# A change to a kernel

A Trainium2 kernel in raw Bass. Each change is traced through the code before it is run; then its result is given, and at the end why.

## The inputs

From the reference program:

~~~python
D_MODEL = 1024
BATCH = 1
SEQ = 1024
DEPTH = 1
DEC_BATCH = 8
DEC_SEQ = 1
PAST_LEN = 2048
PAGE_SIZE = 128
MLA_HEADS = 8
QK_NOPE = 64
QK_ROPE = 32
QK_HEAD = QK_NOPE + QK_ROPE
V_HEAD = 64
Q_LORA = 256
KV_LORA = 256
ROPE_THETA = 10000.0
Q_BLOCK = 128
MLA_SCALE = QK_HEAD ** -0.5
C_CONV = 512
CONV_W = 31
MEM_TOKENS = 256
MEM_HEADS = 4
MEM_HD = 128
MEM_W = MEM_HEADS * MEM_HD
MEM_SCALE = MEM_HD ** -0.5
N_BRANCH = 3
IN_COLS = Q_LORA + KV_LORA + QK_ROPE + 2 * C_CONV + MEM_W + N_BRANCH * D_MODEL
N_EXPERTS = 64
TOP_K = 8
D_EXPERT = 256
D_SHARED = 256
ROUTED_SCALE = 2.5
MOE_BLOCK = 128
EPS = 1e-6
kernel_name = 'mla_conformer_memory_moe_decode_step'
~~~

The reference program's inputs, by name, type and shape:

~~~text
x_prompt: float32 [1, 1024, 1024]
x_sample: float32 [8, 1, 1024]
mem_prompt: float32 [1, 256, 1024]
cache_latent: float32 [1, 160, 128, 256]
cache_krope: float32 [1, 160, 128, 32]
state_conv: float32 [1, 8, 30, 512]
cache_mem_k: float32 [1, 8, 256, 4, 128]
cache_mem_v: float32 [1, 8, 256, 4, 128]
page_table: int32 [8, 16]
g_attn_norm: float32 [1, 1024]
w_in: float32 [1, 1024, 5152]
g_q_lora: float32 [1, 256]
w_uq: float32 [1, 256, 768]
g_q_mla: float32 [1, 96]
g_kv_lora: float32 [1, 256]
w_uk: float32 [1, 256, 8, 64]
w_uv: float32 [1, 256, 8, 64]
g_k_mla: float32 [1, 96]
w_o_mla: float32 [1, 512, 1024]
w_dw: float32 [1, 31, 512]
b_dw: float32 [1, 512]
g_conv_ln: float32 [1, 512]
b_conv_ln: float32 [1, 512]
w_conv_out: float32 [1, 512, 1024]
g_mem_norm: float32 [1, 1024]
w_mem_kv: float32 [1, 1024, 1024]
g_q_mem: float32 [1, 128]
g_k_mem: float32 [1, 128]
w_o_mem: float32 [1, 512, 1024]
w_out: float32 [1, 1024, 1024]
g_ffn_norm: float32 [1, 1024]
w_router: float32 [1, 1024, 64]
b_router: float32 [1, 64]
w_e_gate: float32 [1, 64, 1024, 256]
w_e_up: float32 [1, 64, 1024, 256]
w_e_down: float32 [1, 64, 256, 1024]
w_s_gate: float32 [1, 1024, 256]
w_s_up: float32 [1, 1024, 256]
w_s_down: float32 [1, 256, 1024]
~~~

## The kernel

This version passes the check below. Parts that the changes do not touch are left out, as marked.

~~~python
from contextlib import ExitStack
import numpy as np
import concourse.bass as bass
from concourse import mybir
F32 = mybir.dt.float32
BF16 = mybir.dt.bfloat16
I32 = mybir.dt.int32
ALU = mybir.AluOpType
ACT = mybir.ActivationFunctionType
AX = mybir.AxisListType
P = 128
D = 1024
KD = D // P
SEQ = 1024
NT = SEQ // P
DB = 8
TOK = SEQ + DB
# ... lines 18 to 22 left out
KC = CC // P
CW = 31
HIST = CW - 1
# ... lines 26 to 30 left out
NPAGE = PAST // PAGE
NPHYS = DB * NPAGE + (DB * NPAGE + 3) // 4
NE, TOPK, DE = 64, 8, 256
# ... lines 34 to 39 left out
SC_MEM = MHD ** -0.5
def spread(ap, n, at=1):
    v = ap.unsqueeze(at)
    shape = list(v.shape)
    shape[at] = n
    return v.broadcast_to(shape)
class Core:
    def __init__(self, nc):
        self.nc = nc
        self.stack = ExitStack()
# ... lines 50 to 58 left out
    def sb(self, name, shape, dt=F32):
        return self.stack.enter_context(self.nc.sbuf_tensor(name, shape, dt))
    def ps(self, name, cols=512, dt=F32):
        return self.stack.enter_context(self.nc.psum_tensor(name, [P, cols], dt))
    def sem(self, name):
        self.sems.append(self.nc.alloc_semaphore(name))
        return self.sems[-1]
    def start_at_one(self, engine, sems, names):
        for name in names.split():
            engine.sem_inc(sems[name], 1)
# ... lines 69 to 73 left out
        cleared = c.sem("buffers_cleared")
# ... lines 75 to 99 left out
        pT = c.ps("mem_pT", 1024)
        pK = c.ps("mem_pK")
        pV = c.ps("mem_pV")
        x_in, w_in, g_in, next_in = c.sem("mem_x_in"), c.sem("mem_w_in"), c.sem("mem_g_in"), c.sem("mem_next_in")
        squares, mean, rsq = c.sem("mem_squares"), c.sem("mem_mean"), c.sem("mem_rsq")
        h_ready, hT_psum, hT_ready, kv_psum = c.sem("mem_h_ready"), c.sem("mem_hT_psum"), c.sem("mem_hT_ready"), c.sem("mem_kv_psum")
# ... lines 106 to 190 left out
class Steps:
    def __init__(self, sem, t, per):
        self.sem, self.base, self.per, self.n = sem, t * per, per, 0
    def mark(self, instruction):
        instruction.then_inc(self.sem, 1)
        self.n += 1
    def wait(self, engine):
        engine.wait_ge(self.sem, self.base + self.n)
    def end(self):
        assert self.n == self.per, (self.n, self.per)
# ... lines 201 to 228 left out
        mask = c.sb("mask", [P, SEQ])
# ... lines 230 to 246 left out
        pT = c.ps("pT", 1024)
# ... lines 248 to 260 left out
        S = {n: c.sem("t_" + n) for n in names}
        LOOPS = range(0, NT - 2, 2)
        VS = 16
# ... lines 264 to 382 left out
                    v.tensor_scalar(h[:, :], x[:, :], r1[:, 0:1], None, ALU.mult).then_inc(S["h_ready"], 1)
# ... lines 384 to 452 left out
                        v.sem_inc(S["passed"], 1)
# ... lines 454 to 581 left out
def stage_conv(nc, a, o, keep):
    GROUPS = ((0, 512), (512, 512), (SEQ, DB))
# ... lines 584 to 598 left out
        last = c.sb("last_rows", [HIST, CC])
# ... lines 600 to 602 left out
        pU, pG, pM = c.ps("pU", 1024), c.ps("pG", 1024), c.ps("pM", 1024)
        pX, pT = c.ps("pX"), c.ps("pTc")
        w_in = [c.sem(f"c_w_in{i}") for i in range(KC)]
        S = {n: c.sem("c_" + n) for n in """small_in state_in cleared u_psum sig_ready glu_ready taps_psum taps_ready
            state_psum state_ready tap conv_s mean_psum mean_ready centred squares var_psum sqrt_ready recip normed
            conv_ready last_psum last_ready stored state_moved""".split()}
# ... lines 609 to 722 left out
def stage_sample(nc, a, o, keep):
    LC = LORA + 1
    NG = NPAGE // 4
    JH = NPAGE * NHEAD
    MJ = MT // P
    with Core(nc) as c:
# ... lines 729 to 732 left out
        table = c.sb("pages", [1, DB * NPAGE], I32)
# ... lines 734 to 758 left out
        half = c.sb("half", [P, JH])
        rk = c.sb("rk", [P, NPAGE, NHEAD])
# ... lines 761 to 776 left out
        pT = c.ps("pTs", 1024)
        pK = [c.ps("pKs0"), c.ps("pKs1")]
        pS, pX, pC, pR = c.ps("pSs"), c.ps("pXs"), c.ps("pCs"), c.ps("pRs")
        S = {n: c.sem("s_" + n) for n in """w_in table_in set_v set_a set_p set_d cleared kr_sq rot_v rot_ready krT_psum krT_ready
            cT_psum cT_ready kn_psum sq_ready ss_ready s_psum n_ready r_ready s_ready sT_psum m1_ready m1T_psum m2_ready
            mb_psum centred p_ready ctx_psum den ctx_ready ctxT_psum ctxT_ready mkT_psum mkT_ready ms_psum
            ms_ready used mo_ready end_psum end_v new_in passed passed_p""".split()}
# ... lines 784 to 786 left out
        with c.block() as block:
# ... lines 788 to 840 left out
                def take(b, g):
                    act.wait_ge(S["cT_psum"], NG * b + g + 1)
                    if g >= 2:
                        act.wait_ge(S["kn_psum"], NPAGE * b + 4 * (g - 1))
                    else:
                        act.wait_ge(S["s_psum"], 1 + b)
                    act.activation(cT[g % 2][:, :, :, :], pT[:, :].rearrange("p (n k q) -> p n k q", n=4, k=KL), ACT.Copy).then_inc(S["cT_ready"], 1)
# ... lines 848 to 968 left out
            def _(pe):
                I = keep.ident
                pe.wait_ge(S["w_in"], 48)
                for half_ in range(2):
                    pe.wait_ge(S["set_a"], half_)
                    for h in range(4):
                        for k in range(KL):
                            at = (h * KL + k) * P
# ... lines 977 to 983 left out
                for i in range(4):
                    for h in range(NHEAD):
                        at = (i * NHEAD + h) * DB
# ... lines 987 to 991 left out
                for k in range(KL):
                    for h in range(NHEAD):
                        at = (k * NHEAD + h) * DB
# ... lines 995 to 997 left out
                def turn(p, g):
                    for i in range(4):
                        for k in range(KL):
                            mm = pe.transpose(pT[:, (i * KL + k) * P:(i * KL + k + 1) * P], lat[p][:, 4 * g + i, k * P:(k + 1) * P], I[:, :])
                    mm.then_inc(S["cT_psum"], 1)
# ... lines 1003 to 1067 left out
                    pe.sem_inc(S["passed"], 1)
# ... lines 1069 to 1086 left out
def stage_merge(nc, a, keep):
    GROUPS = tuple((i * (TOK // 3), TOK // 3) for i in range(3))
    NU = 3 * len(GROUPS)
    with Core(nc) as c:
        wg = [c.sb(f"w_gate{p}", [P, 3, KD, P]) for p in range(2)]
# ... lines 1092 to 1095 left out
        pG = [c.ps(f"pGate{i}") for i in range(3)]
        pY = [c.ps(f"pBranch{i}") for i in range(3)]
        S = {n: c.sem("m_" + n) for n in "o_in o_sample unit_psum sig_ready unit_used gated".split()}
        w_in = [c.sem(f"m_w_in{p}") for p in range(2)]
        w_used = c.sem("m_w_used")
        with c.block() as block:
# ... lines 1102 to 1132 left out
            def _(v):
                v.sem_inc(S["unit_used"], 3)
                with v.Fori(0, KD // 2) as j:
                    for p in range(2):
                        cc = 2 * j + p
                        for u in range(NU):
                            at, n = GROUPS[u // 3]
                            merged = keep.mergedT[:, cc, at:at + n]
                            done = 2 * 3 * cc + 2 * (u // 3)
# ... lines 1142 to 1150 left out
            def _(pe):
                branch = (lambda at, n, k: oT[:, 0, k, at:at + n], lambda at, n, k: keep.convT[:, k, at:at + n], lambda at, n, k: oT[:, 1, k, at:at + n])
                with pe.Fori(0, KD // 2) as j:
                    for p in range(2):
                        pe.wait_ge(w_in[p], 96 * j + 96)
                        for u in range(NU):
                            at, n = GROUPS[u // 3]
# ... lines 1158 to 1167 left out
                        pe.wait_ge(S["unit_psum"], NU * (2 * j + p) + NU)
                        pe.sem_inc(w_used, 1)
# ... lines 1170 to 1176 stand in the diff
        w_out = c.sb("w_out", [P, KD, D])
        w_r = c.sb("w_router", [P, KD, NE])
        w_sgu = c.sb("w_sgu", [P, KD, 2 * DE])
# ... lines 1180 to 1182 left out
        before = c.sb("before", [P, P])
        ones = c.sb("ones_f", [P, P])
        valid = c.sb("valid", [P, 2])
# ... lines 1186 to 1200 left out
        mask = c.sb("chosen", [P, NE])
        wsum = c.sb("wsum", [P, 1])
        wr = c.sb("wrecip", [P, 1])
        wt = c.sb("weights", [P, NE])
        cum = c.sb("cum", [P, NE])
        rk = c.sb("rank_raw", [P, NE])
        sg = c.sb("sh_sig", [P, DE])
# ... lines 1208 to 1214 stand in the diff
        pX, pT, pD = c.ps("pXf", 1024), c.ps("pTf", 1024), c.ps("pDf", 1024)
        pR, pGU = c.ps("pRf"), c.ps("pGUf")
# ... lines 1217 to 1229 stand in the diff
                                 a["w_out"][0].rearrange("(k p) n -> p k n", p=P)[:, :, half * 512:(half + 1) * 512]).then_inc(w_out_in[half], 16)
                sp.dma_start(w_r[:, :, :], a["w_router"][0].rearrange("(k p) n -> p k n", p=P)).then_inc(S["w_in"], 16)
                sp.dma_start(w_sgu[:, :, 0:DE], a["w_s_gate"][0].rearrange("(k p) n -> p k n", p=P)).then_inc(S["w_in"], 16)
                sp.dma_start(w_sgu[:, :, DE:2 * DE], a["w_s_up"][0].rearrange("(k p) n -> p k n", p=P)).then_inc(S["w_in"], 16)
                sp.dma_start(w_sd[:, :, :], a["w_s_down"][0].rearrange("(k p) n -> p k n", p=P)).then_inc(S["w_in"], 16)
# ... lines 1235 to 1253 left out
                sp.wait_ge(S["h2_stored"], 1 + 16 * NTT)
                sp.wait_ge(S["acc_stored"], 1 + 16 * NTT)
                sp.wait_ge(S["trash_in"], 16 * 2 * (TRASH // 64))
            @block.gpsimd
            def _(pool):
# ... lines 1259 to 1270 stand in the diff
                        act.wait_ge(S["x_cleared"], 1)
                    act.activation(mT[:, :, 0:width], keep.mergedT[:, :, cols], ACT.Copy).then_inc(S["mT_ready"], 1)
# ... lines 1273 to 1291 left out
                with act.Fori(0, NT // 2 - 1) as j:
                    for p in range(2):
                        t = 2 * j + p
                        tile(t, p, bass.ds((t + 1) * P, P), P)
                tile(NT - 2, 0, slice(SEQ - P, SEQ), P)
                tile(NT - 1, 1, slice(SEQ, TOK), DB)
# ... lines 1298 to 1306 stand in the diff
                    if not first:
                        v.wait_ge(S["acc_ready"], t)
                    v.tensor_tensor(x2s[p][:, :], pX[:, :], x[:, :], ALU.add).then_inc(S["x2_ready"], 1)
                    v.wait_ge(S["squares"], t + 1)
                    v.tensor_scalar(n1[:, :], ss[:, :], 1.0 / D, EPS, ALU.mult, ALU.add).then_inc(S["mean"], 1)
# ... lines 1312 to 1314 left out
                def tile(t, p, sample=0, last=False):
                    own = Steps(S["steps"], t, VS)
# ... lines 1317 to 1319 left out
                    v.sem_inc(S["passed"], 1)
                    own.mark(v.max(out=m8[:, :], in_=bi[:, :]))
                    own.wait(v)
                    v.sem_inc(S["passed"], 1)
# ... lines 1324 to 1330 left out
                    own.wait(v)
                    own.mark(v.tensor_reduce(wsum[:, :], wt[:, :], AX.X, ALU.add))
                    own.wait(v)
                    own.mark(v.tensor_scalar(wsum[:, :], wsum[:, :], 1e-30 if sample else 0.0, None, ALU.add))
# ... lines 1335 to 1368 stand in the diff
                        tile(2 * j + p, p)
                tile(NT - 2, 0)
                v.wait_ge(S["x2_psum"], 1 + NT)
                v.wait_ge(S["x2_ready"], 1 + NT)
                v.memset(mT[:, :, :], 0.0)
# ... lines 1374 to 1386 stand in the diff
                def project(t):
                    pe.wait_ge(S["mT_ready"], t + 1)
# ... lines 1389 to 1394 left out
                def tile(t, last=False):
                    pe.wait_ge(S["h2_ready"], t + 1)
                    pe.wait_ge(S["shT_ready"], 1 + t)
                    for k in range(KD):
# ... lines 1399 to 1408 stand in the diff
                    pe.wait_ge(S["sh_ready"], 1 + 2 * t)
# ... lines 1410 to 1426 left out
                    mm.then_inc(S["down_psum"], 1)
                project(0)
                with pe.Fori(0, NT) as t:
# ... lines 1430 to 1461 stand in the diff
            return eng.value_load(keep.passes[0:1, 0:1], min_val=1, max_val=-(-TOK // CAP))
        def over_experts(eng, start, body, end=None):
            n = passes_of(eng)
            with eng.Fori(0, n) as q:
                if start:
                    start(q)
                with eng.Fori(0, NE // W - 1) as j:
                    for r in range(W):
                        body(q, j, r, False)
                for r in range(W):
                    body(q, NE // W - 1, r, True)
# ... lines 1473 to 1657 stand in the diff
    keep = Keep()
# ... lines 1659 to 1664 stand in the diff
        keep.mergedT = top.sb("mergedT", [P, KD, TOK])
        with Core(nc) as mid:
# ... lines 1667 to 1688 left out
            keep.oT_s = mid.sb("oT_s", [P, 4, DB])
# ... lines 1690 to 1697 stand in the diff
def constants():
    positions = np.arange((NPAGE + 1) * P)
    positions[PAST:] = PAST
    rates = (10000.0 ** (-np.arange(ROPE // 2, dtype=np.float32) / (ROPE // 2))).astype(np.float32)
# ... lines 1702 to 1708 stand in the diff
        sin=np.concatenate([sin, sin], 1),
# ... lines 1710 to 1719 stand in the diff
        "w_dw", "b_dw", "g_conv_ln", "b_conv_ln", "w_conv_out", "g_mem_norm", "w_mem_kv", "g_q_mem", "g_k_mem", "w_o_mem",
        "w_out", "g_ffn_norm", "w_router", "b_router", "w_e_gate", "w_e_up", "w_e_down", "w_s_gate", "w_s_up", "w_s_down"]
# ... lines 1722 to 1745 left out
~~~

## The check

Each version is built for the chip and then run in the instruction-level simulator with its race detector on. The run must end, and the outputs must be finite and agree with the reference within bounds. A version can fail by a data race, a semaphore race, a deadlock, NaN or inf, wrong values, a read of memory that it has not written, or a refusal by the build. The simulator fills memory that was never written with NaN and refuses most reads of bytes that still belong to an earlier tile.

## Change 1, to the kernel above

~~~diff
--- before.py
+++ after.py
@@ -1170,7 +1170,10 @@
 CAP = 192
 TRASH = CAP
 ROWS = TOK + TRASH
-BIG = 1.0e6
+GR = 32
+NG_E = CAP // GR
+GT = -(-(-(-TOK // GR)) // NG_E) * NG_E
+ROUND = 12582912.0
 def stage_mixer(nc, a, keep):
     NTT = NT + 1
     with Core(nc) as c:
@@ -1208,7 +1211,17 @@
         sgg = c.sb("sh_gate", [P, DE])
         sh = c.sb("sh_h", [P, DE])
         shT = c.sb("sh_hT", [P, 2, P])
-        cst = c.sb("val_consts", [P, NTT, 3])
+        tokid = c.sb("token_ids", [P, NTT])
+        ebase = c.sb("expert_base", [P, NE])
+        kth = c.sb("kth", [P, TOPK])
+        pre = [c.sb(f"prefix{i}", [P, GR + NE]) for i in range(2)]
+        posm = c.sb("chosen_place", [P, NE])
+        sel = c.sb("place_hot", [P, TOPK, NE])
+        picked = c.sb("picked", [P, TOPK, NE])
+        dest = c.sb("record_place", [P, NE])
+        dest8 = c.sb("record_place8", [P, TOPK])
+        dest_i = [c.sb(f"record_row{p}", [P, TOPK], I32) for p in range(2)]
+        rec = [c.sb(f"record{p}", [P, TOPK, 2]) for p in range(2)]
         thr = c.sb("thresholds", [1, 6])
         over = c.sb("over", [1, 6])
         cmax = c.sb("cmax", [1, 2])
@@ -1217,13 +1230,17 @@
         w_out_in = [c.sem(f"f_w_out_in{half}") for half in range(2)]
         S = {n: c.sem("f_" + n) for n in """w_in small_in set_p trash_in x_in x_cleared mT_ready x2_psum x2_ready squares
             mean rsq h2_ready h2_stored hT_psum hT_ready route_psum sc_ready steps mask_ready rank_psum tab_ready
-            sig_ready sh_ready shT_psum shT_ready down_psum acc_ready acc_stored count passed""".split()}
-        VS = 13
+            sig_ready sh_ready shT_psum shT_ready down_psum acc_ready acc_stored count passed
+            table_filled rec_ready rec_stored places""".split()}
+        VS = 8
+        VP = 15
         with c.block() as block:
             @block.sync
             def _(sp):
+                sp.dma_start(keep.table, a["k_table"]).then_inc(S["table_filled"], 16)
                 for dst, src in ((g_f[:, :], a["g_ffn_norm"][0].partition_broadcast(P)), (b_r[:, :], a["b_router"][0].partition_broadcast(P)),
-                                 (before[:, :], a["k_before"]), (valid[:, :], a["k_valid"]), (cst[:, :, :], a["k_vals"]), (thr[:, :], a["k_thresholds"])):
+                                 (before[:, :], a["k_before"]), (valid[:, :], a["k_valid"]), (thr[:, :], a["k_thresholds"]),
+                                 (tokid[:, :], a["k_tokid"]), (ebase[:, :], a["k_ebase"]), (kth[:, :], a["k_kth"])):
                     sp.dma_start(dst, src).then_inc(S["small_in"], 16)
                 for half in range(2):
                     sp.dma_start(w_out[:, :, half * 512:(half + 1) * 512],
@@ -1259,12 +1276,27 @@
                 pool.memset(ones[:, :], 1.0).then_inc(S["set_p"], 1)
                 pool.memset(zero[:, :], 0.0).then_inc(S["set_p"], 1)
                 pool.memset(cum[:, :], 0.0).then_inc(S["set_p"], 1)
-                with pool.Fori(0, NTT) as t:
+                def norm(t):
                     pool.wait_ge(S["mean"], t + 1)
                     pool.tensor_tensor(r1[:, :], n1[:, :], keep.mhalf[:, 0:1], ALU.pow).then_inc(S["rsq"], 1)
+                def record(t, p, rows):
+                    pool.wait_ge(S["rec_ready"], t + 1)
+                    pool.sem_inc(S["passed"], 1)
+                    for k in range(TOPK):
+                        pool.indirect_dma_start(out=keep.table, out_offset=bass.IndirectOffsetOnAxis(ap=dest_i[p][0:rows, k:k + 1], axis=0),
+                                                in_=rec[p][0:rows, k, :], in_offset=None).then_inc(S["rec_stored"], 16)
+                norm(0)
+                pool.wait_ge(S["table_filled"], 16)
+                with pool.Fori(0, NT // 2) as j:
+                    for p in range(2):
+                        norm(2 * j + p + 1)
+                        record(2 * j + p, p, P)
+                record(NT, 0, DB)
+                pool.wait_ge(S["rec_stored"], 1 + 128 * (NTT + 1))
             @block.scalar
             def _(act):
                 c.start_at_one(act, S, "x2_ready x2_psum tab_ready h2_stored acc_stored shT_ready count sh_ready acc_ready")
+                act.sem_inc(S["rec_stored"], 1 + 128)
                 def take_merged(t, cols, width):
                     act.wait_ge(S["x2_psum"], 1 + t)
                     if width < P:
@@ -1298,9 +1330,10 @@
                 tile(NT, 0, None, 0)
             @block.vector
             def _(v):
-                v.wait_ge(S["small_in"], 96)
+                v.wait_ge(S["small_in"], 128)
                 v.wait_ge(S["set_p"], 3)
-                v.tensor_copy(keep.vals[:, :, 0:3, :], spread(cst[:, :, :], NE, 3))
+                for buf in pre:
+                    v.memset(buf[:, 0:GR], 0.0)
                 def head(t, p, first=False):
                     v.wait_ge(S["x_in"], 16 * t + 16)
                     v.wait_ge(S["x2_psum"], 1 + t + 1)
@@ -1335,34 +1368,50 @@
                     own.wait(v)
                     own.mark(v.reciprocal(wr[:, :], wsum[:, :]))
                     own.wait(v)
-                    own.mark(v.tensor_scalar(wt[:, :], wt[:, :], wr[:, 0:1], 2.5, ALU.mult, ALU.mult))
-                    own.wait(v)
-                    for i in range(3, 6):
-                        part = keep.vals[:, t, i, :]
-                        if i < 5:
-                            own.mark(v.tensor_copy(part, wt[:, :]))
-                            own.wait(v)
-                            own.mark(v.tensor_tensor(wt[:, :], wt[:, :], part, ALU.subtract))
-                            own.wait(v)
-                        else:
-                            v.tensor_copy(part, wt[:, :]).then_inc(S["tab_ready"], 1)
+                    v.tensor_scalar(wt[:, :], wt[:, :], wr[:, 0:1], 2.5, ALU.mult, ALU.mult).then_inc(S["tab_ready"], 1)
                     v.wait_ge(S["sig_ready"], t + 1)
                     v.tensor_tensor(sgg[:, :], sg[:, :], pGU[:, 0:DE], ALU.mult).then_inc(S["sh_ready"], 1)
                     v.wait_ge(S["sh_ready"], 1 + 2 * t + 1)
                     v.tensor_tensor(sh[:, :], sgg[:, :], pGU[:, DE:2 * DE], ALU.mult).then_inc(S["sh_ready"], 1)
                     if not last:
                         head(t + 1, 1 - p)
+                    own.end()
+                    place = Steps(S["places"], t, VP)
+                    place.mark(v.tensor_copy(pre[0][:, GR:], mask[:, :]))
+                    for i in range(6):
+                        place.wait(v)
+                        place.mark(v.tensor_tensor(pre[(i + 1) % 2][:, GR:], pre[i % 2][:, GR:], pre[i % 2][:, GR - 2 ** i:GR + NE - 2 ** i], ALU.add))
+                    place.wait(v)
+                    place.mark(v.tensor_tensor(posm[:, :], pre[0][:, GR:], mask[:, :], ALU.mult))
+                    place.wait(v)
+                    v.tensor_tensor(sel[:, :, :], spread(posm[:, :], TOPK), spread(kth[:, :], NE, 2), ALU.is_equal)
                     v.wait_ge(S["rank_psum"], t + 1)
                     v.tensor_tensor(rk[:, :], pR[:, 128:128 + NE], cum[:, :], ALU.add).then_inc(S["count"], 1)
-                    v.wait_ge(S["count"], 1 + 3 * t + 1)
-                    v.tensor_tensor(cum[:, :], pR[:, 256:256 + NE], cum[:, :], ALU.add)
-                    v.scalar_tensor_tensor(rk[:, :], rk[:, :], BIG, mask[:, :], ALU.add, ALU.mult).then_inc(S["count"], 1)
-                    v.wait_ge(S["count"], 1 + 3 * t + 2)
-                    v.tensor_scalar(keep.rank[:, t, :], rk[:, :], -BIG, None, ALU.add).then_inc(S["count"], 1)
+                    v.wait_ge(S["count"], 1 + 2 * t + 1)
+                    v.tensor_tensor(cum[:, :], pR[:, 256:256 + NE], cum[:, :], ALU.add).then_inc(S["count"], 1)
+                    place.mark(v.tensor_scalar(dest[:, :], rk[:, :], 0.5 - GR / 2, 1.0 / GR, ALU.add, ALU.mult))
+                    place.wait(v)
+                    place.mark(v.tensor_scalar(dest[:, :], dest[:, :], ROUND, None, ALU.add))
+                    place.wait(v)
+                    place.mark(v.tensor_scalar(dest[:, :], dest[:, :], -ROUND, 1.0 - GR * NE * GT, ALU.add, ALU.mult))
+                    v.scalar_tensor_tensor(rk[:, :], rk[:, :], float(NE * GT), ebase[:, :], ALU.mult, ALU.add)
+                    place.wait(v)
+                    place.mark(v.tensor_tensor(dest[:, :], dest[:, :], rk[:, :], ALU.add))
+                    place.wait(v)
+                    place.mark(v.tensor_tensor(picked[:, :, :], sel[:, :, :], spread(dest[:, :], TOPK), ALU.mult))
+                    place.wait(v)
+                    place.mark(v.tensor_reduce(dest8[:, :], picked[:, :, :], AX.X, ALU.add))
+                    place.wait(v)
+                    v.wait_ge(S["rec_stored"], 1 + 128 * t)
+                    v.tensor_copy(dest_i[p][:, :], dest8[:, :])
+                    v.tensor_copy(rec[p][:, :, 0], tokid[:, t:t + 1].broadcast_to([P, TOPK]) if isinstance(t, int) else tokid[:, bass.ds(t, 1)].broadcast_to([P, TOPK]))
+                    place.mark(v.tensor_tensor(picked[:, :, :], sel[:, :, :], spread(wt[:, :], TOPK), ALU.mult))
+                    place.wait(v)
+                    v.tensor_reduce(rec[p][:, :, 1], picked[:, :, :], AX.X, ALU.add).then_inc(S["rec_ready"], 1)
+                    place.end()
                     v.wait_ge(S["down_psum"], t + 1)
                     v.wait_ge(S["acc_stored"], 1 + 16 * t)
                     v.tensor_tensor(acc[:, :], pD[:, :], x2s[p][:, :], ALU.add).then_inc(S["acc_ready"], 1)
-                    own.end()
                 head(0, 0, first=True)
                 with v.Fori(0, NT // 2 - 1) as j:
                     for p in range(2):
@@ -1374,13 +1423,13 @@
                 v.memset(x[:, :], 0.0).then_inc(S["x_cleared"], 1)
                 tile(NT - 1, 1)
                 tile(NT, 0, sample=1, last=True)
-                v.wait_ge(S["count"], 1 + 3 * NTT)
+                v.wait_ge(S["count"], 1 + 2 * NTT)
                 v.tensor_reduce(cmax[:, 0:1], cum[0:1, :], AX.X, ALU.max).then_inc(S["count"], 1)
-                v.wait_ge(S["count"], 1 + 3 * NTT + 1)
+                v.wait_ge(S["count"], 1 + 2 * NTT + 1)
                 v.tensor_scalar(over[:, :], thr[:, :], cmax[:, 0:1], None, ALU.is_lt).then_inc(S["count"], 1)
-                v.wait_ge(S["count"], 1 + 3 * NTT + 2)
+                v.wait_ge(S["count"], 1 + 2 * NTT + 2)
                 v.tensor_reduce(cmax[:, 1:2], over[:, :], AX.X, ALU.add).then_inc(S["count"], 1)
-                v.wait_ge(S["count"], 1 + 3 * NTT + 3)
+                v.wait_ge(S["count"], 1 + 2 * NTT + 3)
                 v.tensor_copy(keep.passes[:, :], cmax[:, 1:2]).then_inc(S["count"], 1)
             @block.tensor
             def _(pe):
@@ -1399,10 +1448,10 @@
                         mm = pe.transpose(pT[:, k * P:(k + 1) * P], h2[:, k * P:(k + 1) * P], keep.ident[:, :])
                     mm.then_inc(S["hT_psum"], 1)
                     pe.wait_ge(S["w_in"], 64)
-                    pe.wait_ge(S["small_in"], 96)
+                    pe.wait_ge(S["small_in"], 128)
                     pe.wait_ge(S["set_p"], 3)
                     pe.wait_ge(S["hT_ready"], t + 1)
-                    pe.wait_ge(S["count"], 1 + 3 * t)
+                    pe.wait_ge(S["count"], 1 + 2 * t)
                     for k in range(KD):
                         mm = pe.matmul(pR[:, 0:NE], hT[:, k, :], w_r[:, k, :], start=k == 0, stop=k == KD - 1)
                     mm.then_inc(S["route_psum"], 1)
@@ -1430,32 +1479,34 @@
                     tile(t)
                 tile(NT, last=True)
 def stage_experts(nc, a, o, keep):
-    NTT = NT + 1
     CB = CAP - P
+    CQ = D // 4
     W = 4
-    Y0 = 8
+    Y0 = 3 * W
     with Core(nc) as c:
-        wgu = [c.sb(f"we_gu{p}", [P, KD, 2 * DE]) for p in range(2)]
-        wd = [c.sb(f"we_d{p}", [P, 2, D]) for p in range(2)]
-        xg = [c.sb(f"xg{p}", [P, 2, D]) for p in range(2)]
+        wg = [c.sb(f"we_g{p}", [P, KD, DE]) for p in range(W)]
+        wu = [c.sb(f"we_u{p}", [P, KD, DE]) for p in range(W)]
+        wd = [c.sb(f"we_d{p}", [P, 2, D]) for p in range(W)]
+        xg = [c.sb(f"xg{p}", [P, NG_E, CQ]) for p in range(2)]
         xT = [c.sb(f"xT{p}", [P, KD, CAP]) for p in range(2)]
         yb = [c.sb(f"yb{p}", [P, 2, D]) for p in range(2)]
-        slots = c.sb("slots", [P, CAP])
-        trash = c.sb("trash", [P, 2])
-        hot = c.sb("hot", [P, NTT, CAP], BF16)
-        row = c.sb("row", [P, 2, 6])
-        idxf = c.sb("idxf", [P, 2])
-        idx = [c.sb(f"idx{i}", [P, 2], I32) for i in range(W)]
-        wc = [c.sb(f"wc{i}", [P, 2]) for i in range(W)]
-        sg = c.sb("sg", [P, 2, CAP])
-        gs = c.sb("gs", [P, 2, CAP])
-        h = c.sb("h_e", [P, 2, CAP])
-        pT = [c.ps(f"pTe{i}") for i in range(2)]
+        tab = c.sb("slot_table", [GR, NE, NG_E, 2])
+        rows4 = c.sb("quarter_rows", [P, NE, NG_E], I32)
+        rows1 = c.sb("slot_rows", [P, NE, 2], I32)
+        share = c.sb("slot_weights", [P, NE, 2])
+        gi = [c.sb(f"gather_rows{r}", [P, NG_E], I32) for r in range(W)]
+        si = [c.sb(f"add_rows{r}", [P, 2], I32) for r in range(W)]
+        wc = [c.sb(f"wc{r}", [P, 2]) for r in range(W)]
+        sg = [c.sb(f"silu{p}", [P, 2, CAP]) for p in range(2)]
+        h = [c.sb(f"h_e{p}", [P, 2, CAP]) for p in range(2)]
+        pG = [c.ps(f"pGe{p}") for p in range(2)]
+        pU = [c.ps(f"pUe{p}") for p in range(2)]
         pY = [c.ps(f"pYe{i}") for i in range(2)]
-        pG, pU, pI = c.ps("pGe"), c.ps("pUe"), c.ps("pIe")
-        S = {n: c.sem("e_" + n) for n in """const_in cleared hot_ready tbl_psum steps idx_ready xT_psum xT_ready gu_psum
-            sig_ready gate_ready h_ready y_psum y_vec y_act passed copied slots_moved rows_added""".split()}
-        w_in = [c.sem(f"e_w_in{p}") for p in range(2)]
+        pZ = c.ps("pZe")
+        S = {n: c.sem("e_" + n) for n in """table_in rows_ready gi_ready si_ready g_psum u_psum silu_ready h_ready xT_ready y_psum y_act y_vec
+            rows_added passed copied""".split()}
+        gu_in = [c.sem(f"e_gu_in{p}") for p in range(W)]
+        d_in = [c.sem(f"e_d_in{p}") for p in range(W)]
         x_in = [c.sem(f"e_x_in{p}") for p in range(2)]
         added = [c.sem(f"e_added{g}") for g in range(2)]
         def passes_of(eng):
@@ -1473,185 +1524,175 @@
                 if end:
                     end(q)
             return n
+        n_of = (P, CB)
+        quarter = keep.h_dram.rearrange("t (a n) -> (t a) n", a=4)
         with c.block() as block:
             @block.sync
             def _(sp):
-                sp.dma_start(slots[:, :], a["k_slots"]).then_inc(S["const_in"], 16)
-                sp.dma_start(trash[:, :], a["k_trash"]).then_inc(S["const_in"], 16)
+                def table(q):
+                    sp.wait_ge(S["y_psum"], Y0 + 3 * NE * q)
+                    sp.dma_start(tab[:, :, :, :], keep.table.rearrange("(i e g) v -> i e g v", i=GR, e=NE)[:, :, bass.ds(NG_E * q, NG_E), :]).then_inc(S["table_in"], 16)
                 def load(q, j, r, last):
                     e = W * j + r
-                    p = r % 2
-                    sp.wait_ge(S["y_psum"], 4 * (NE * q + e) + 4)
-                    row_ = e if last else bass.ds(e, 1)
-                    for dst, name in ((wgu[p][:, :, 0:DE], "w_e_gate"), (wgu[p][:, :, DE:2 * DE], "w_e_up"), (wd[p][:, :, :], "w_e_down")):
-                        src = a[name][0][e:e + 1] if last else a[name][0][row_]
-                        sp.dma_start(dst, src.rearrange("o (k p) n -> p (o k) n", p=P)).then_inc(w_in[p], 16)
+                    sp.wait_ge(S["y_psum"], 3 * (NE * q + e) + 3)
+                    for dst, name, sem in ((wg[r][:, :, :], "w_e_gate", gu_in[r]), (wu[r][:, :, :], "w_e_up", gu_in[r]), (wd[r][:, :, :], "w_e_down", d_in[r])):
+                        src = a[name][0][e:e + 1] if last else a[name][0][bass.ds(e, 1)]
+                        layout = "o (k p) n -> p (o k) n" if name == "w_e_down" else "o (p k) n -> p (o k) n"
+                        sp.dma_start(dst, src.rearrange(layout, p=P)).then_inc(sem, 16)
                     if r == W - 1:
                         sp.sem_inc(S["passed"], 1)
-                n = over_experts(sp, None, load)
+                n = over_experts(sp, table, load)
                 for g in range(2):
-                    sp.wait_ge(added[g], n * (16 * NE))
+                    sp.wait_ge(added[g], n * (16 * NE) + 16)
                 for i in range(4):
                     sp.dma_start(o["y_prompt"][i * 256:(i + 1) * 256, :], keep.acc_dram[i * 256:(i + 1) * 256, :]).then_inc(S["copied"], 16)
                 sp.dma_start(o["y_sample"], keep.acc_dram[SEQ:TOK, :]).then_inc(S["copied"], 16)
                 sp.wait_ge(S["copied"], 80)
             @block.gpsimd
             def _(pool):
-                n_of = (P, CB)
-                def gather(q, j, r):
-                    u = NE * q + W * j + r
-                    pool.wait_ge(S["idx_ready"], 1 + u + 1)
-                    pool.wait_ge(S["xT_psum"], 1 + 4 * u)
+                for g in range(2):
+                    pool.sem_inc(added[g], 16)
+                def gather(q, j, r, ahead):
+                    u = NE * q + W * j + r + ahead
+                    s = (r + ahead) % W
+                    pool.wait_ge(S["gi_ready"], u + 1)
+                    pool.wait_ge(S["xT_ready"], 1 + u)
                     pool.sem_inc(S["passed"], 1)
-                    for g in range(2):
-                        pool.indirect_dma_start(out=xg[r % 2][0:n_of[g], g, :], out_offset=None, in_=keep.h_dram[:, :],
-                                                in_offset=bass.IndirectOffsetOnAxis(ap=idx[r % W][0:n_of[g], g:g + 1], axis=0)).then_inc(x_in[r % 2], 16)
+                    for g in range(NG_E):
+                        pool.indirect_dma_start(out=xg[s % 2][:, g, :], out_offset=None, in_=quarter,
+                                                in_offset=bass.IndirectOffsetOnAxis(ap=gi[s][:, g:g + 1], axis=0)).then_inc(x_in[s % 2], 16)
                 def start(q):
-                    gather(q, 0, 0)
-                    gather(q, 0, 1)
+                    for ahead in range(3):
+                        gather(q, 0, 0, ahead)
                 def body(q, j, r, last):
                     u = NE * q + W * j + r
-                    if not (last and r >= W - 2):
-                        gather(q, j, r + 2)
-                    for g in range(2):
-                        pool.wait_ge(S["y_vec"], 1 + 2 * u + g + 1)
-                        pool.wait_ge(S["y_act"], 1 + 2 * u + g + 1)
-                        pool.sem_inc(S["passed"], 1)
-                        pool.indirect_dma_start(out=keep.acc_dram[:, :], out_offset=bass.IndirectOffsetOnAxis(ap=idx[r][0:n_of[g], g:g + 1], axis=0),
-                                                in_=yb[r % 2][0:n_of[g], g, :], in_offset=None, compute_op=ALU.add).then_inc(added[g], 16)
+                    if not (last and r >= W - 3):
+                        gather(q, j, r, 3)
                     for g in range(2):
                         pool.wait_ge(added[g], 16 * u + 16)
                     pool.sem_inc(S["rows_added"], 1)
+                    for g in range(2):
+                        if g == 0:
+                            pool.wait_ge(S["y_act"], 3 + 3 * u + 2)
+                        else:
+                            pool.wait_ge(S["y_act"], 3 + 3 * u + 3)
+                            pool.wait_ge(S["y_vec"], 1 + u + 1)
+                        pool.sem_inc(S["passed"], 1)
+                        pool.indirect_dma_start(out=keep.acc_dram[:, :], out_offset=bass.IndirectOffsetOnAxis(ap=si[r][0:n_of[g], g:g + 1], axis=0),
+                                                in_=yb[r % 2][0:n_of[g], g, :], in_offset=None, compute_op=ALU.add).then_inc(added[g], 16)
                 over_experts(pool, start, body)
             @block.scalar
             def _(act):
                 act.sem_inc(S["rows_added"], 1)
-                act.sem_inc(S["xT_psum"], 4)
-                c.start_at_one(act, S, "xT_psum rows_added tbl_psum idx_ready xT_ready h_ready y_vec y_act")
-                def take(q, j, r):
+                act.sem_inc(S["h_ready"], 2)
+                act.sem_inc(S["y_act"], 3)
+                act.sem_inc(S["y_vec"], 1)
+                act.sem_inc(S["xT_ready"], 2)
+                def silu(q, j, r):
                     u = NE * q + W * j + r
-                    for s in range(4):
-                        act.wait_ge(S["xT_psum"], 5 + 4 * u + s + 1)
-                        act.activation(xT[r % 2][:, 2 * s:2 * s + 2, :], pT[s % 2][:, 0:2 * CAP].rearrange("p (k n) -> p k n", k=2), ACT.Copy).then_inc(S["xT_ready"], 1)
+                    act.wait_ge(S["g_psum"], u + 1)
+                    act.wait_ge(S["h_ready"], u + 1)
+                    act.activation(sg[r % 2][:, :, :], pG[r % 2][:, 0:2 * CAP].rearrange("p (f n) -> p f n", f=2), ACT.Silu).then_inc(S["silu_ready"], 1)
                 def body(q, j, r, last):
                     u = NE * q + W * j + r
-                    act.wait_ge(S["gu_psum"], u + 1)
-                    act.activation(sg[:, :, :], pG[:, 0:2 * CAP].rearrange("p (f n) -> p f n", f=2), ACT.Sigmoid).then_inc(S["sig_ready"], 1)
                     if not (last and r == W - 1):
-                        take(q, j, r + 1)
+                        silu(q, j + (r + 1) // W, (r + 1) % W)
                     act.wait_ge(S["rows_added"], 1 + u)
-                    for g in range(2):
-                        n = (P, CB)[g]
-                        act.wait_ge(S["y_psum"], Y0 + 4 * u + 2 * g + 2)
-                        act.activation(yb[r % 2][0:n, g, 512:D], pY[1][0:n, :], ACT.Copy, scale=wc[r][0:n, g:g + 1]).then_inc(S["y_act"], 1)
-                over_experts(act, lambda q: take(q, 0, 0), body)
+                    act.wait_ge(S["si_ready"], u + 1)
+                    for half in range(2):
+                        act.wait_ge(S["y_psum"], Y0 + 3 * u + half + 1)
+                        act.activation(yb[r % 2][:, 0, half * 512:(half + 1) * 512], pY[half][:, :], ACT.Copy, scale=wc[r][:, 0:1]).then_inc(S["y_act"], 1)
+                    act.wait_ge(S["y_psum"], Y0 + 3 * u + 3)
+                    act.activation(yb[r % 2][0:CB, 1, 512:D], pZ[CB:2 * CB, :], ACT.Copy, scale=wc[r][CB:2 * CB, 1:2]).then_inc(S["y_act"], 1)
+                over_experts(act, lambda q: silu(q, 0, 0), body)
             @block.vector
             def _(v):
-                v.memset(pI[:, :], 0.0).then_inc(S["cleared"], 1)
-                v.wait_ge(S["const_in"], 32)
-                def table(q, j, r, last=False):
-                    e = W * j + r
-                    u = NE * q + e
-                    v.wait_ge(S["tbl_psum"], 1 + u)
-                    rank = keep.rank[:, :, e:e + 1] if isinstance(e, int) else keep.rank[:, :, bass.ds(e, 1)]
-                    v.tensor_tensor(hot[:, :, :], spread(slots[:, :], NTT), rank.broadcast_to([P, NTT, CAP]), ALU.is_equal).then_inc(S["hot_ready"], 1)
-                def rows(q, j, r):
+                def rows(q):
+                    v.wait_ge(S["table_in"], 16 * q + 16)
+                    v.wait_ge(S["y_act"], 3 + 3 * NE * q)
+                    for i in range(4):
+                        at = slice(GR * i, GR * i + GR)
+                        v.tensor_scalar(rows4[at, :, :], tab[:, :, :, 0], 4.0, float(i), ALU.mult, ALU.add)
+                        v.tensor_copy(rows1[at, :, 0], tab[:, :, i, 0])
+                        v.tensor_copy(share[at, :, 0], tab[:, :, i, 1])
+                        v.tensor_copy(rows1[at, :, 1], tab[:, :, 4 + i % 2, 0])
+                        e = v.tensor_copy(share[at, :, 1], tab[:, :, 4 + i % 2, 1])
+                    e.then_inc(S["rows_ready"], 1)
+                    v.wait_ge(S["rows_ready"], q + 1)
+                def of(e):
+                    return slice(e, e + 1) if isinstance(e, int) else bass.ds(e, 1)
+                def gather_ring(q, j, r, ahead):
+                    v.tensor_copy(gi[(r + ahead) % W][:, :], rows4[:, of(W * j + r + ahead), :].rearrange("p o g -> p (o g)")).then_inc(S["gi_ready"], 1)
+                def add_ring(q, j, r, ahead):
+                    s = (r + ahead) % W
+                    v.tensor_copy(si[s][:, :], rows1[:, of(W * j + r + ahead), :].rearrange("p o g -> p (o g)"))
+                    v.tensor_copy(wc[s][:, :], share[:, of(W * j + r + ahead), :].rearrange("p o g -> p (o g)")).then_inc(S["si_ready"], 1)
+                def turn(q, j, r, uses):
                     u = NE * q + W * j + r
-                    own = Steps(S["steps"], u, 4)
-                    v.wait_ge(S["tbl_psum"], 1 + u + 1)
-                    own.mark(v.tensor_copy(row[:, :, :], pI[:, 0:12].rearrange("p (g n) -> p g n", g=2)))
-                    own.wait(v)
-                    own.mark(v.scalar_tensor_tensor(row[:, :, 2], row[:, :, 2], -1.0, trash[:, :], ALU.add, ALU.mult))
-                    own.wait(v)
-                    v.tensor_reduce(wc[r % W][:, :], row[:, :, 3:6], AX.X, ALU.add)
-                    own.mark(v.tensor_reduce(idxf[:, :], row[:, :, 0:3], AX.X, ALU.add))
-                    own.wait(v)
-                    own.mark(v.tensor_copy(idx[r % W][:, :], idxf[:, :]))
-                    own.wait(v)
-                    own.end()
-                    v.sem_inc(S["idx_ready"], 1)
+                    p = r % 2
+                    v.wait_ge(x_in[p], 16 * NG_E * uses + 16 * NG_E)
+                    v.transpose(xT[p][:, :, :].rearrange("p c (g i) -> p g c i", g=NG_E), xg[p][:, :, :].rearrange("p g (j c) -> p g c j", c=KD)).then_inc(S["xT_ready"], 1)
+                def gate(q, j, r):
+                    u = NE * q + W * j + r
+                    v.wait_ge(S["silu_ready"], u + 1)
+                    v.wait_ge(S["u_psum"], u + 1)
+                    v.tensor_tensor(h[r % 2][:, :, :], sg[r % 2][:, :, :], pU[r % 2][:, 0:2 * CAP].rearrange("p (f n) -> p f n", f=2), ALU.mult).then_inc(S["h_ready"], 1)
                 def start(q):
-                    table(q, 0, 0)
-                    rows(q, 0, 0)
-                    table(q, 0, 1)
-                    rows(q, 0, 1)
+                    rows(q)
+                    for ahead in range(3):
+                        gather_ring(q, 0, 0, ahead)
+                    add_ring(q, 0, 0, 0)
+                    turn(q, 0, 0, NE // 2 * q)
+                    turn(q, 0, 1, NE // 2 * q)
+                    gate(q, 0, 0)
                 def body(q, j, r, last):
                     u = NE * q + W * j + r
-                    ahead = not (last and r >= W - 2)
-                    if ahead:
-                        table(q, j, r + 2)
-                    v.wait_ge(S["sig_ready"], u + 1)
-                    v.tensor_tensor(gs[:, :, :], sg[:, :, :], pG[:, 0:2 * CAP].rearrange("p (f n) -> p f n", f=2), ALU.mult).then_inc(S["gate_ready"], 1)
-                    v.wait_ge(S["gate_ready"], u + 1)
-                    v.tensor_tensor(h[:, :, :], gs[:, :, :], pU[:, 0:2 * CAP].rearrange("p (f n) -> p f n", f=2), ALU.mult).then_inc(S["h_ready"], 1)
+                    if not (last and r >= W - 3):
+                        gather_ring(q, j, r, 3)
+                    if not (last and r == W - 1):
+                        add_ring(q, j, r, 1)
+                    if not (last and r >= W - 2):
+                        turn(q, j + (r + 2) // W, (r + 2) % W, NE // 2 * q + W // 2 * j + (r + 2) // 2)
+                    if not (last and r == W - 1):
+                        gate(q, j + (r + 1) // W, (r + 1) % W)
                     v.wait_ge(S["rows_added"], 1 + u)
-                    if ahead:
-                        rows(q, j, r + 2)
-                    for g in range(2):
-                        n = (P, CB)[g]
-                        v.wait_ge(S["y_psum"], Y0 + 4 * u + 2 * g + 1)
-                        v.tensor_scalar(yb[r % 2][0:n, g, 0:512], pY[0][0:n, :], wc[r][0:n, g:g + 1], None, ALU.mult).then_inc(S["y_vec"], 1)
-                def end(q):
-                    v.wait_ge(S["tbl_psum"], 1 + NE * q + NE)
-                    v.tensor_scalar(slots[:, :], slots[:, :], float(CAP), None, ALU.add).then_inc(S["slots_moved"], 1)
-                    v.wait_ge(S["slots_moved"], q + 1)
-                over_experts(v, start, body, end)
+                    v.wait_ge(S["si_ready"], u + 1)
+                    v.wait_ge(S["y_psum"], Y0 + 3 * u + 3)
+                    v.tensor_scalar(yb[r % 2][0:CB, 1, 0:512], pZ[0:CB, :], wc[r][0:CB, 1:2], None, ALU.mult).then_inc(S["y_vec"], 1)
+                over_experts(v, start, body)
             @block.tensor
             def _(pe):
                 pe.sem_inc(S["y_psum"], Y0)
-                pe.wait_ge(S["cleared"], 1)
-                n_of = ((0, P), (P, CB))
-                def table(q, j, r):
-                    e = W * j + r
-                    u = NE * q + e
-                    pe.wait_ge(S["hot_ready"], u + 1)
-                    pe.wait_ge(S["idx_ready"], 1 + u)
-                    for g, (at, n) in enumerate(n_of):
-                        for t in range(NTT):
-                            col = keep.vals[:, t, :, e:e + 1] if isinstance(e, int) else keep.vals[:, t, :, bass.ds(e, 1)]
-                            mm = pe.matmul(pI[0:n, 6 * g:6 * g + 6], hot[:, t, at:at + n], col.rearrange("p c o -> p (c o)"), start=t == 0, stop=t == NTT - 1)
-                    mm.then_inc(S["tbl_psum"], 1)
-                def turn(q, j, r, uses):
+                def gate_up(q, j, r):
                     u = NE * q + W * j + r
-                    pe.wait_ge(x_in[r % 2], 32 * uses + 32)
-                    for s in range(4):
-                        if s >= 2:
-                            pe.wait_ge(S["xT_ready"], 1 + 4 * u + s - 1)
-                        else:
-                            pe.wait_ge(S["xT_ready"], 1 + 4 * u)
-                        for k in range(2):
-                            for g, (at, n) in enumerate(n_of):
-                                kk = 2 * s + k
-                                mm = pe.transpose(pT[s % 2][:, k * CAP + at:k * CAP + at + n], xg[r % 2][0:n, g, kk * P:(kk + 1) * P], keep.ident[0:n, 0:n])
-                        mm.then_inc(S["xT_psum"], 1)
-                def start(q):
-                    table(q, 0, 0)
-                    table(q, 0, 1)
-                    turn(q, 0, 0, NE // 2 * q)
-                def body(q, j, r, last):
-                    u = NE * q + W * j + r
-                    p = r % 2
-                    uses = NE // 2 * q + W // 2 * j + r // 2
-                    pe.wait_ge(w_in[p], 48 * uses + 48)
-                    pe.wait_ge(S["xT_ready"], 1 + 4 * u + 4)
-                    pe.wait_ge(S["h_ready"], 1 + u)
-                    for dst, base in ((pG, 0), (pU, DE)):
+                    pe.wait_ge(gu_in[r], 32 * (NE // W * q + j) + 32)
+                    pe.wait_ge(S["xT_ready"], 2 + u + 1)
+                    pe.wait_ge(S["h_ready"], u + 1)
+                    for dst, w, done in ((pG, wg, "g_psum"), (pU, wu, "u_psum")):
                         for f in range(2):
                             for k in range(KD):
-                                mm = pe.matmul(dst[:, f * CAP:(f + 1) * CAP], wgu[p][:, k, base + f * P:base + (f + 1) * P], xT[p][:, k, :], start=k == 0, stop=k == KD - 1)
-                    mm.then_inc(S["gu_psum"], 1)
-                    if not (last and r >= W - 2):
-                        table(q, j, r + 2)
+                                mm = pe.matmul(dst[r % 2][:, f * CAP:(f + 1) * CAP], w[r][:, k, f * P:(f + 1) * P], xT[r % 2][:, k, :], start=k == 0, stop=k == KD - 1)
+                        mm.then_inc(S[done], 1)
+                def down(q, j, r):
+                    u = NE * q + W * j + r
+                    pe.wait_ge(d_in[r], 16 * (NE // W * q + j) + 16)
+                    pe.wait_ge(S["h_ready"], 2 + u + 1)
+                    for half in range(2):
+                        pe.wait_ge(S["y_act"], 3 * u + half + 1)
+                        for f in range(2):
+                            mm = pe.matmul(pY[half][:, :], h[r % 2][:, f, 0:P], wd[r][:, f, half * 512:(half + 1) * 512], start=f == 0, stop=f == 1)
+                        mm.then_inc(S["y_psum"], 1)
+                    pe.wait_ge(S["y_act"], 3 * u + 3)
+                    pe.wait_ge(S["y_vec"], u + 1)
+                    for f in range(2):
+                        for half in range(2):
+                            mm = pe.matmul(pZ[half * CB:(half + 1) * CB, :], h[r % 2][:, f, P:CAP], wd[r][:, f, half * 512:(half + 1) * 512], start=f == 0, stop=f == 1)
+                    mm.then_inc(S["y_psum"], 1)
+                def body(q, j, r, last):
                     if not (last and r == W - 1):
-                        turn(q, j, r + 1, NE // 2 * q + W // 2 * j + (r + 1) // 2)
-                    pe.wait_ge(S["h_ready"], 1 + u + 1)
-                    for g, (at, n) in enumerate(n_of):
-                        for half in range(2):
-                            pe.wait_ge(S["y_vec"] if half == 0 else S["y_act"], 1 + 2 * u + g)
-                            for f in range(2):
-                                mm = pe.matmul(pY[half][0:n, :], h[:, f, at:at + n], wd[p][:, f, half * 512:(half + 1) * 512], start=f == 0, stop=f == 1)
-                            mm.then_inc(S["y_psum"], 1)
-                over_experts(pe, start, body)
+                        gate_up(q, j + (r + 1) // W, (r + 1) % W)
+                    down(q, j, r)
+                over_experts(pe, lambda q: gate_up(q, 0, 0), body)
 class Keep:
     pass
 def program(nc, a, o):
@@ -1659,6 +1700,7 @@
     keep.o_dram = nc.dram_tensor("attention_out", [NT, P, 2, 4 * P], F32, kind="Internal").ap()
     keep.h_dram = nc.dram_tensor("tokens_normed", [ROWS, D], F32, kind="Internal").ap()
     keep.acc_dram = nc.dram_tensor("sums", [ROWS, D], F32, kind="Internal").ap()
+    keep.table = nc.dram_tensor("slot_records", [GR * NE * GT, 2], F32, kind="Internal").ap()
     with Core(nc) as top:
         keep.ident = top.sb("ident", [P, P])
         keep.mhalf = top.sb("minus_half", [P, 16])
@@ -1690,8 +1732,6 @@
             keep.moT_s = mid.sb("moT_s", [P, MH, DB])
             stage_sample(nc, a, o, keep)
             stage_merge(nc, a, keep)
-        keep.rank = top.sb("rank", [P, NT + 1, NE])
-        keep.vals = top.sb("vals", [P, NT + 1, 6, NE], BF16)
         keep.passes = top.sb("passes", [1, 1], I32)
         stage_mixer(nc, a, keep)
         stage_experts(nc, a, o, keep)
@@ -1702,7 +1742,6 @@
     angles = positions.astype(np.float32)[:, None] * rates[None]
     cos, sin = np.cos(angles), np.sin(angles)
     row, column, tile = np.arange(P), np.arange(SEQ), np.arange(NT + 1)
-    grid = np.zeros((P, NT + 1))
     made = dict(
         ident=np.eye(P),
         cos=np.concatenate([cos, cos], 1),
@@ -1710,10 +1749,11 @@
         mask=np.where(column[None, :] <= column[:, None], 0.0, -1e30),
         before=np.triu(np.ones((P, P)), 1),
         valid=np.stack([np.ones(P), row < DB], 1),
-        vals=np.stack([grid + P * tile[None], grid + row[:, None], grid + 1], 2),
-        thresholds=(CAP * np.arange(-(-TOK // CAP)))[None],
-        slots=np.broadcast_to(np.arange(CAP), (P, CAP)),
-        trash=-np.stack([TOK + row, TOK + P + row], 1))
+        tokid=P * tile[None] + row[:, None],
+        ebase=np.broadcast_to(GT * np.arange(NE), (P, NE)),
+        kth=np.broadcast_to(1 + np.arange(TOPK), (P, TOPK)),
+        table=np.broadcast_to(TOK + (GR * np.arange(GT)[None, None, :, None] + np.arange(GR)[:, None, None, None]) % TRASH, (GR, NE, GT, 1)).reshape(-1, 1) * [[1.0, 0.0]],
+        thresholds=(CAP * np.arange(-(-TOK // CAP)))[None])
     return {"k_" + name: np.ascontiguousarray(table, dtype=np.float32) for name, table in made.items()}
 _INS = ["x_prompt", "x_sample", "mem_prompt", "cache_latent", "cache_krope", "state_conv", "cache_mem_k", "cache_mem_v",
         "page_table", "g_attn_norm", "w_in", "g_q_lora", "w_uq", "g_q_mla", "g_kv_lora", "w_uk", "w_uv", "g_k_mla", "w_o_mla",
~~~

### Trace

1. Hunks in order.
   - Constants: `BIG` goes; `GR=32`, `NG_E=6`, `GT` and `ROUND` come.
   - Mixer buffers: `cst` goes; `tokid, ebase, kth, pre, posm, sel, picked, dest, dest8, dest_i, rec` come.
   - Mixer semaphores: `table_filled rec_ready rec_stored places`; `VS` 13 to 8, `VP=15`.
   - Mixer SP: fills `keep.table` and makes eight small loads.
   - Mixer Pool: `norm`, then `record` with eight scatters per tile.
   - Mixer ACT: `rec_stored` starts at 129.
   - Mixer Vector: prefix sums, places, records; `count` goes from 3 to 2 per tile.
   - Mixer PE: constants follow.
   - Experts: weights in four slots, quarter-row gathers, Vector transposes, PSUM `pG pU pY` in pairs and `pZ`, new semaphores.
   - Program: `keep.table` comes; `rank` and `vals` go. `constants` follows.

2. Constants. ceil(1032/32)=33, rounded up to a multiple of 6 gives `GT`=36. The table has 32*64*36=73728 records. `k_table` reshapes to (73728, 1) times [[1,0]], giving (73728, 2), which fits `keep.table`.

3. Small loads: g_f, b_r, before, valid, thr, tokid, ebase, kth make eight, so 128. Vector and PE both wait for 128.

4. `own` marks. The removed block held one weight mark and two marks for each of i=3 and i=4, five in all; 13-5=8 = `VS`. `own.end()` now stands before `place`, and no `own` mark follows it.

5. `place` marks: copy 1, six prefix steps 7, posm 8, three on dest 11, dest+rk 12, picked 13, dest8 14, picked 15. `VP` agrees.

6. Prefix sums. The read is `pre[i % 2][:, GR - 2 ** i:GR + NE - 2 ** i]`; at i=0 columns 31..94, at i=5 columns 0..63. Who writes columns 0..31? `v.memset(buf[:, 0:GR], 0.0)` does, for both buffers, and the first step's wait on the later marked copy stands between. After i=5 the result is in `pre[0]`, which posm reads. Chosen experts get 1..8, matching `kth`.

7. Place arithmetic. For rk=31, (31-15.5)/32=0.48 rounds to 0; for rk=32, 0.516 rounds to 1. The sum rk*2304 + 36e + g*(1-73728) is (rk-32g)*2304 + 36e + g, the layout `(i e g)`. The sum's values reach about 2.38 million, under 2^24, so they are exact.

8. Same-engine order on Vector. The Trainium skill's Vector page says that the drain does not make a same-engine read-after-write safe with nothing between two consecutive ops; a semaphore is wanted. So each dependent pair is checked for a wait that covers its writer.
   - `sel` is written unmarked. The next op, rk, increments `count`, and `v.wait_ge(S["count"], 1 + 2 * t + 1)` follows. Its reader `picked` comes many waited ops later. Vector is strict FIFO, so this closes.
   - rk is written, then read by the first dest op: the same `count` wait covers it. For t=0 it wants 2, from the start value 1 plus one.
   - The unmarked `dest_i` and `rec[..., 0]` writes are consumed by Pool after `rec_ready`, which a later Vector op raises. This closes too.

9. Now the rk rewrite. The lines are:
   `place.mark(v.tensor_scalar(dest[:, :], dest[:, :], -ROUND, ...))`
   `v.scalar_tensor_tensor(rk[:, :], rk[:, :], float(NE * GT), ebase[:, :], ...)`
   `place.wait(v)`
   `place.mark(v.tensor_tensor(dest[:, :], dest[:, :], rk[:, :], ALU.add))`.
   Which instruction does the wait cover? At t=0 `place.n` is 11 after the -ROUND op, so the wait is `places >= 11`, met when that op finishes. The `scalar_tensor_tensor` stands after the mark and increments nothing. The add reads rk straight after it.
   Could another semaphore close it? Between the two stands only `place.wait`; `rec_stored` comes later. No other Vector op intervenes. The wait can pass while the rk write is still in the pipe, so the add may read unscaled rk. At t=8 the picture repeats with `places >= 131`. Every trip has this unordered read of `rk_raw` columns 0..63. The other unmarked ops among the `place` steps precede a marked op that a later wait names; here the order is reversed. This is a data race on SBUF.

10. `rec_stored`. Tile t waits for 1+128t; the start is 129. At t=2 it wants 257, meaning record 0 landed. Record 1 may be in flight on the same semaphore, since Pool issues it once `rec_ready` reaches 2. The DMA page warns that two in-flight DMAs on one semaphore can fill the count early, here with `dest_i[0]` and `rec[0]` about to be overwritten. That is a second suspicion, possible rather than certain, and met at tile 2 only. The final wait 1+128*10=1281 equals 129+9*128.

11. Norm order: `norm(t+1)` precedes `record(t)`. Vector runs `head(t+1)` before `place` of tile t, so `mean` arrives first and no cycle forms.

12. Experts, PSUM: pG 2, pU 2, pY 2 and pZ 1 make seven banks. SBUF: weights 96 KiB, xg 12, xT 12, yb 16, the rest about 12; no tight space.

13. Experts, reuse.
   - PE writes `pY[half]` after `y_act >= 3u+half+1`; with start 3 this means ACT's read for u-1.
   - `pZ` is read by ACT on partitions 64..127 and Vector on 0..63, different quadrants.
   - `yb[r % 2]` is guarded by `rows_added >= 1+u`: Pool waits `added >= 16u+16`, start 16, so the adds through u-1 have landed.
   - `gi` slot (r+3)%4 last served u-1, whose gathers `turn` waited for.
   - `xT` for u+2 is written after `gate(u)` saw `u_psum`, so PE has finished reading it.
   - Gather for u+3 wants `xT_ready >= u+4`, start 2, so the turn of u+1, done in body u-1. No cycle.

14. Experts, Vector pairs. In `add_ring` the unmarked `si` copy precedes the marked `wc` copy. In `rows` the last copy is marked and waited. Both are ordered.

15. Weighing. The counts and the place arithmetic hold, and the expert stage's rings close. The rk rewrite in step 9 is unordered with its reader on every schedule and is met in the first tile, ahead of the shared-count doubt of step 10. The race detector should report a data race on `rk`.

Verdict before the run: it fails with a data race (chance of passing: 12 in 100).

### Result

The version failed with a data race.

~~~text
RaceCondition: Single-core race (core 0)
READ(rank_raw) without proper synchronization with prior op WRITE(rank_raw) which is DVE instruction #1205, but this READ is only synchronized with DVE instructions through #1204.
Prior Instruction I-7964 : DVE TensorScalarPtr out=[dt.float32@rank_raw_set:[[64, 128], [1, 64]]] in=[dt.float32@rank_raw_set:[[64, 128], [1, 64]], 2304, dt.float32@expert_base_set:[[64, 128], [1, 64]]] op0=AluOpType.mult reverse0=False op1=AluOpType.add reverse1=False apply_transpose=False is_tensor_scalar_addr=False is_scalar_tensor_tensor=True is_tensor_tensor_scan=False negate_second_output=False 
Current Instruction I-7968 : DVE TensorTensor wait:S[f_places]>=R[DVE_tmp_7965] out=[dt.float32@record_place_set:[[64, 128], [1, 64]]] in=[dt.float32@record_place_set:[[64, 128], [1, 64]], dt.float32@rank_raw_set:[[64, 128], [1, 64]]] op=AluOpType.add  update:S[f_places]++1
~~~

## Trying a fix

Step 9 found it: #1205 is the `rank_raw` rewrite, and I-7968's `f_places` wait reaches only #1204, the `-ROUND` op. Marking order must put the rewrite first. Step 10's shared `rec_stored` count is the same gap across DMAs: record t needs record t-1 landed.

~~~diff
--- before.py
+++ after.py
@@ -1282,4 +1282,5 @@
                 def record(t, p, rows):
                     pool.wait_ge(S["rec_ready"], t + 1)
+                    pool.wait_ge(S["rec_stored"], 1 + 128 * (t + 1))
                     pool.sem_inc(S["passed"], 1)
                     for k in range(TOPK):
@@ -1394,6 +1395,6 @@
                     place.mark(v.tensor_scalar(dest[:, :], dest[:, :], ROUND, None, ALU.add))
                     place.wait(v)
+                    v.scalar_tensor_tensor(rk[:, :], rk[:, :], float(NE * GT), ebase[:, :], ALU.mult, ALU.add)
                     place.mark(v.tensor_scalar(dest[:, :], dest[:, :], -ROUND, 1.0 - GR * NE * GT, ALU.add, ALU.mult))
-                    v.scalar_tensor_tensor(rk[:, :], rk[:, :], float(NE * GT), ebase[:, :], ALU.mult, ALU.add)
                     place.wait(v)
                     place.mark(v.tensor_tensor(dest[:, :], dest[:, :], rk[:, :], ALU.add))
~~~

The next wait now names an op issued after the `rk` rewrite, and the rewrite still follows the wait for the first `dest` op, which reads `rk`. `VP` stays 15. Pool's new wait asks 129 before record 0 and 257 before record 1, counts that earlier work supplies, so no cycle forms. The expert stage has not been reached yet; its transposes, shared `pZ` bank and quarter gathers are the main remaining risk. Chance of passing: 70 in 100.

The patched version stopped with an error in the simulator.

~~~text
RuntimeError: Attempt to update semaphore #135 f_rec_stored in software dma but it must start at 0 and instead its value is 129
~~~

### A second try, on top of the first

The first fault is gone: no race on `rank_raw` is reported. Another, hidden by it, now shows: `act.sem_inc(S["rec_stored"], 1 + 128)` puts 129 in a semaphore that Pool's scatters then increment, and the message wants 0 there, as the Trainium skill's DMA page does. The change set that seed; the first try built on it. `pool.sem_inc(added[g], 16)` is the same slip before the adds. Both DMA semaphores must count from 0, with head starts only on sequencer counts. So `record` waits for its own 128*(t+1), then raises `rec_free`, seeded 2; Vector's wait for t+1 covers records through t-2. Pool waits for `added` 16u+16 after issuing, then raises `rows_added`, seeded 2, so 1+u still covers adds through u-2. Post-issue waits avoid zero or negative targets.

~~~diff
--- before.py
+++ after.py
@@ -1232,5 +1232,5 @@
             mean rsq h2_ready h2_stored hT_psum hT_ready route_psum sc_ready steps mask_ready rank_psum tab_ready
             sig_ready sh_ready shT_psum shT_ready down_psum acc_ready acc_stored count passed
-            table_filled rec_ready rec_stored places""".split()}
+            table_filled rec_ready rec_stored rec_free places""".split()}
         VS = 8
         VP = 15
@@ -1282,9 +1282,10 @@
                 def record(t, p, rows):
                     pool.wait_ge(S["rec_ready"], t + 1)
-                    pool.wait_ge(S["rec_stored"], 1 + 128 * (t + 1))
                     pool.sem_inc(S["passed"], 1)
                     for k in range(TOPK):
                         pool.indirect_dma_start(out=keep.table, out_offset=bass.IndirectOffsetOnAxis(ap=dest_i[p][0:rows, k:k + 1], axis=0),
                                                 in_=rec[p][0:rows, k, :], in_offset=None).then_inc(S["rec_stored"], 16)
+                    pool.wait_ge(S["rec_stored"], 128 * (t + 1))
+                    pool.sem_inc(S["rec_free"], 1)
                 norm(0)
                 pool.wait_ge(S["table_filled"], 16)
@@ -1294,9 +1295,8 @@
                         record(2 * j + p, p, P)
                 record(NT, 0, DB)
-                pool.wait_ge(S["rec_stored"], 1 + 128 * (NTT + 1))
             @block.scalar
             def _(act):
                 c.start_at_one(act, S, "x2_ready x2_psum tab_ready h2_stored acc_stored shT_ready count sh_ready acc_ready")
-                act.sem_inc(S["rec_stored"], 1 + 128)
+                act.sem_inc(S["rec_free"], 2)
                 def take_merged(t, cols, width):
                     act.wait_ge(S["x2_psum"], 1 + t)
@@ -1404,5 +1404,5 @@
                     place.mark(v.tensor_reduce(dest8[:, :], picked[:, :, :], AX.X, ALU.add))
                     place.wait(v)
-                    v.wait_ge(S["rec_stored"], 1 + 128 * t)
+                    v.wait_ge(S["rec_free"], t + 1)
                     v.tensor_copy(dest_i[p][:, :], dest8[:, :])
                     v.tensor_copy(rec[p][:, :, 0], tokid[:, t:t + 1].broadcast_to([P, TOPK]) if isinstance(t, int) else tokid[:, bass.ds(t, 1)].broadcast_to([P, TOPK]))
@@ -1545,5 +1545,5 @@
                 n = over_experts(sp, table, load)
                 for g in range(2):
-                    sp.wait_ge(added[g], n * (16 * NE) + 16)
+                    sp.wait_ge(added[g], n * (16 * NE))
                 for i in range(4):
                     sp.dma_start(o["y_prompt"][i * 256:(i + 1) * 256, :], keep.acc_dram[i * 256:(i + 1) * 256, :]).then_inc(S["copied"], 16)
@@ -1552,6 +1552,4 @@
             @block.gpsimd
             def _(pool):
-                for g in range(2):
-                    pool.sem_inc(added[g], 16)
                 def gather(q, j, r, ahead):
                     u = NE * q + W * j + r + ahead
@@ -1571,7 +1569,4 @@
                         gather(q, j, r, 3)
                     for g in range(2):
-                        pool.wait_ge(added[g], 16 * u + 16)
-                    pool.sem_inc(S["rows_added"], 1)
-                    for g in range(2):
                         if g == 0:
                             pool.wait_ge(S["y_act"], 3 + 3 * u + 2)
@@ -1582,8 +1577,11 @@
                         pool.indirect_dma_start(out=keep.acc_dram[:, :], out_offset=bass.IndirectOffsetOnAxis(ap=si[r][0:n_of[g], g:g + 1], axis=0),
                                                 in_=yb[r % 2][0:n_of[g], g, :], in_offset=None, compute_op=ALU.add).then_inc(added[g], 16)
+                    for g in range(2):
+                        pool.wait_ge(added[g], 16 * u + 16)
+                    pool.sem_inc(S["rows_added"], 1)
                 over_experts(pool, start, body)
             @block.scalar
             def _(act):
-                act.sem_inc(S["rows_added"], 1)
+                act.sem_inc(S["rows_added"], 2)
                 act.sem_inc(S["h_ready"], 2)
                 act.sem_inc(S["y_act"], 3)
~~~

Every software DMA semaphore now starts at 0, and each record or add set lands before the next is issued, so no wait can be filled by a later DMA. Vector needs records only through t-2 and adds through u-2, so the tighter Pool order closes no cycle. One semaphore is added. The expert stage is still unreached: `v.transpose` layouts, `pZ` read by two engines and the gathers could yet fail. Chance of passing: 70 in 100.

The patched version passed the check.

The run confirms the patch; it was not run on a chip. It cures both faults but adds more order than needed: Pool waits out each record before the next `norm`, and each add set before the next gather. That overlap is given up. "with head starts only on sequencer counts" is too wide: engine counts such as `y_act` start above 0, and `h2_stored` and `acc_stored`, whose waits count in steps of 16, start at 1, and the version passes. The lines that raise those two are left out. The message speaks of software DMA.

## Why change 1 failed

`Steps.wait` covers only what stands up to the last marked op, as the code and the first message show. Before the change, the unmarked `cum` write stood in front of an op that raised `count`, so a later wait covered it.

The second rule comes from the second message: a semaphore that a software DMA increments must be 0 at its first use. The Trainium skill's DMA page asks the same of a DMA semaphore. Before the change `added` had no seed, because Pool waited for `16 * u + 16` after issuing the adds, and the mixer issued no record scatters.

Swapping the two ops is a real cure: the mark comes from a later op on a strict FIFO engine.

A chip could be harmed by the first fault too. The Trainium skill's Vector page says the drain does not make a same-engine read-after-write safe, and it measured stale tails on trn2. Stale `rk` columns would give unscaled places and scatter records to wrong rows. No chip run is shown.

The trace in hindsight. Step 9 decided the first result, and it rested on no left-out line.

The trace missed the second fault. Steps 10 and 13 count from the start values 129 and 16 without asking whether a software DMA may begin on a semaphore that is not 0. Step 15's "the expert stage's rings close" therefore rests on a seed that the simulator's rule forbids.

Step 10 is false in "met at tile 2 only". The early fill is open for tiles 2 to 8, since each waits for `1 + 128 * t` while the next record may already be in flight. By the code the doubt is real: those increments are ordered neither after the wait nor after the ones it counted. No run reported it, and the patched version removes it by letting each record land before the next is issued.

Step 13 overstates the guard on `yb`. `rows_added >= 1 + u`, from the start value 1, needs only Pool's bodies through u-1, and body u-1 waits for `added >= 16u`, so the adds through u-2 have landed, not through u-1. That is enough, because the two `yb` buffers alternate and the one for u was last used by u-2. The patched version keeps that distance with a start value of 2.

The other numbers recount: 8 and 15 marks, 131 at t=8, 73728 records, 1281 at the end.

To carry over. When a diff inserts an unmarked Vector op between a marked op and its counting wait, check whether a later op reads what the unmarked op wrote; that wait covers only work up to the mark. When it seeds a semaphore, check that no software DMA increments it.
